# A change to a kernel

A Trainium2 kernel in raw Bass. Each change is traced through the code before it is run; then its result is given, and at the end why.

## The inputs

From the reference program:

~~~python
D_MODEL = 2048
BATCH = 1
SEQ = 256
DEPTH = 1
DEC_BATCH = 8
DEC_SEQ = 1
PAST_LEN = 1024
PAGE_SIZE = 128
A_HEADS = 8
A_DH = 128
A_W = A_HEADS * A_DH
MOBA_BLOCK = 256
MOBA_TOPK = 3
MOBA_Q_CHUNK = 32
T5_BUCKETS = 32
T5_MAX_DIST = 128
R_HEADS = 4
R_DK = 256
R_DV = 256
R_KW = R_HEADS * R_DK
R_VW = R_HEADS * R_DV
RET_CHUNK = 128
RET_ROPE_BASE = 10000.0
M_HEADS = 4
M_DH = 256
M_W = M_HEADS * M_DH
N_MEM = 256
D_FF = 5632
EPS = 1e-6
NEG_INF = -1e30
IN_SECTIONS = (A_W, A_W, A_W, R_KW, R_KW, R_VW, R_VW, M_W)
SPLIT_POINTS = tuple(int(s) for s in np.cumsum(IN_SECTIONS)[:-1])
IN_COLS = int(sum(IN_SECTIONS))
kernel_name = "hybrid_moba_retention_memory_decoder_step"
_drawn_inputs = setup_inputs
def setup_inputs(seed: int = 0) -> dict:
    key = jax.random.key(seed)
    ks = iter(jax.random.split(key, 48))
    n_pages = PAST_LEN // PAGE_SIZE
    used = DEC_BATCH * n_pages
    n_pool = used + used // 4
    def nrm(shape, scale):
        return jax.random.normal(next(ks), shape, jnp.float32) * scale
    def gain(shape):
        return 1.0 + nrm(shape, 0.05)
    page_table = jax.random.permutation(next(ks), n_pool)[:used].reshape(DEC_BATCH, n_pages).astype(jnp.int32)
    return {
        "x_prompt": nrm((BATCH, SEQ, D_MODEL), 1.0),
        "x_sample": nrm((DEC_BATCH, DEC_SEQ, D_MODEL), 1.0),
        "mem_prompt": nrm((BATCH, N_MEM, D_MODEL), 1.0),
        "cache_k": nrm((DEPTH, n_pool, PAGE_SIZE, A_HEADS, A_DH), 1.0),
        "cache_v": nrm((DEPTH, n_pool, PAGE_SIZE, A_HEADS, A_DH), 1.0),
        "cache_mem_k": nrm((DEPTH, DEC_BATCH, N_MEM, M_HEADS, M_DH), 1.0),
        "cache_mem_v": nrm((DEPTH, DEC_BATCH, N_MEM, M_HEADS, M_DH), 1.0),
        "state_ret": nrm((DEPTH, DEC_BATCH, R_HEADS, R_DK, R_DV), 0.1),
        "page_table": page_table,
        "t5_table": nrm((T5_BUCKETS, A_HEADS), 0.5),
        "ffn1_norm": gain((DEPTH, D_MODEL)),
        "ffn1_w1": nrm((DEPTH, D_MODEL, D_FF), D_MODEL ** -0.5),
        "ffn1_w3": nrm((DEPTH, D_MODEL, D_FF), D_MODEL ** -0.5),
        "ffn1_w2": nrm((DEPTH, D_FF, D_MODEL), D_FF ** -0.5),
        "mix_norm": gain((DEPTH, D_MODEL)),
        "mem_norm": gain((DEPTH, D_MODEL)),
        "w_in": nrm((DEPTH, D_MODEL, IN_COLS), D_MODEL ** -0.5),
        "w_mem_kv": nrm((DEPTH, D_MODEL, 2 * M_W), D_MODEL ** -0.5),
        "w_gate": nrm((DEPTH, D_MODEL, 3 * D_MODEL), D_MODEL ** -0.5),
        "b_gate": nrm((DEPTH, 3 * D_MODEL), 0.1),
        "w_br_moba": nrm((DEPTH, A_W, D_MODEL), A_W ** -0.5),
        "w_br_ret": nrm((DEPTH, R_VW, D_MODEL), R_VW ** -0.5),
        "w_br_mem": nrm((DEPTH, M_W, D_MODEL), M_W ** -0.5),
        "w_out": nrm((DEPTH, D_MODEL, D_MODEL), D_MODEL ** -0.5),
        "ffn2_norm": gain((DEPTH, D_MODEL)),
        "ffn2_w1": nrm((DEPTH, D_MODEL, D_FF), D_MODEL ** -0.5),
        "ffn2_w3": nrm((DEPTH, D_MODEL, D_FF), D_MODEL ** -0.5),
        "ffn2_w2": nrm((DEPTH, D_FF, D_MODEL), D_FF ** -0.5),
        "final_norm": gain((D_MODEL,)),
    }
def setup_inputs(seed=0):
    import zlib
    import numpy as np
    out = dict(_drawn_inputs(seed))
    spreads = {}
    factors = {'b_gate': 4.43, 'ffn2_norm': 3.003}
    for name, (base, spread) in spreads.items():
        noise = np.random.default_rng([zlib.crc32(name.encode()), seed]).standard_normal(out[name].shape)
        drawn = base * np.exp(spread * noise) if base else spread * noise
        out[name] = jnp.asarray(drawn.astype(out[name].dtype))
    for name, factor in factors.items():
        out[name] = (out[name] * factor).astype(out[name].dtype)
    return out
~~~

## The kernel

This version passes the check below. Parts that the changes do not touch are left out, as marked.

~~~python
import numpy as np
import concourse.bass as bass
import concourse.mybir as mybir
F32 = mybir.dt.float32
F32R = mybir.dt.float32r
I32 = mybir.dt.int32
ALU = mybir.AluOpType
ACT = mybir.ActivationFunctionType
AX = mybir.AxisListType
P = 128
D_MODEL, SEQ, DEC, PAST, PAGE = 2048, 256, 8, 1024, 128
A_HEADS, A_DH, MOBA_BLOCK, MOBA_TOPK, T5_BUCKETS, T5_MAX_DIST = 8, 128, 256, 3, 32, 128
# ... lines 13 to 17 left out
KT = D_MODEL // P
BT = BR_W // P
UK, UC = 8, 256
# ... lines 21 to 46 left out
def constants():
# ... lines 48 to 59 left out
    return {
        "ident": np.eye(P, dtype=np.float32),
# ... lines 62 to 68 left out
def build(nc, d, o, sem, PS, block):
    base = -(-nc.sbuf_base // 64) * 64
    def at(name, shape, offset, dt=F32):
        return nc.alloc_sbuf_tensor_at(name, [P, *shape], dt, offset=base + offset)
    ROWT = N * 4
    T8 = BT * ROWT
    A_X = 0
    A_H = A_X + KT * ROWT
    A_HID = A_H + 2 * KT * ROWT
    A_RAW = A_HID + 2 * HID * ROWT
    A_SPLIT = A_RAW + 4 * UK * UC * 4
    A_EV = A_SPLIT + 4 * UK * UC * 4
    A_SMALL = A_EV + 8 * ROWT
    A_MID = A_SMALL + 2656
# ... lines 83 to 87 left out
    D1 = D0 + 8192
    D2 = D1 + 8192
    M_END = D2 + 4352
    assert M_END + 256 <= nc.sbuf_usable_end - base
    xT = at("xT", [KT, N], A_X)
    hH = at("hH", [KT, N], A_H, F32R)
    hL = at("hL", [KT, N], A_H + KT * ROWT, F32R)
    hidH = at("hidH", [HID, N], A_HID, F32R)
    hidL = at("hidL", [HID, N], A_HID + HID * ROWT, F32R)
    gH = at("gH", [KT, N], A_HID, F32R)
    gL = at("gL", [KT, N], A_HID + KT * ROWT, F32R)
    hid2H = at("hid2H", [HID, N], A_H, F32R)
    hid2L = at("hid2L", [HID, N], A_H + HID * ROWT, F32R)
    raw = at("raw", [4, UK, UC], A_RAW)
    splitH = at("splitH", [2, UK, UC], A_SPLIT, F32R)
    splitL = at("splitL", [2, UK, UC], A_SPLIT + 2 * UK * UC * 4, F32R)
    EV = at("EV", [8, N], A_EV)
    off = A_SMALL
    def small(name, shape, dt=F32):
        nonlocal off
        t = at(name, shape, off, dt)
        off += -(-int(np.prod(shape)) * 4 // 32) * 32
        assert off <= A_MID
        return t
    ident = small("ident_s", [P])
    ones = small("ones", [P])
    gT = small("gT", [P])
    A_RINV = off
    rinv = small("rinv", [N])
    bias0 = small("bias0", [A_HEADS])
    MX = small("MX", [2, 2, 2])
# ... lines 119 to 125 stand in the diff
    mtok = at("mtok", [2, D_MODEL], A_MID)
    xtok = at("xtok", [2, D_MODEL], A_MID + 16384)
    stok = at("stok", [D_MODEL], A_MID + 32768)
    diag = at("diag", [3, P], A_MID + 40960)
    tsum = at("tsum", [4, 8], A_MID + 40960 + 1536)
    rmem = at("rmem", [N_MEM], D2)
    junk = at("junk", [D_MODEL], A_EV)
    memH = at("memH", [KT, N_MEM], A_HID, F32R)
    memL = at("memL", [KT, N_MEM], A_HID + KT * N_MEM * 4, F32R)
    yT = at("yT", [KT, N], A_HID)
# ... lines 136 to 142 stand in the diff
    T5 = A_MID + 32768
    t5w = at("t5w", [A_HEADS], T5)
    bkp = at("bkp", [SEQ], T5 + 64)
    bkd = at("bkd", [PAST], T5 + 1088)
    t5row = at("t5row", [2 * SEQ], T5 + 5184)
    biasD0 = at("biasD0", [NPAGES * A_HEADS], T5 + 7232)
    ring = at("ring", [RING, BR_W], M_RING)
    normX = at("normX", [KT, N], M_RING)
    qB = at("qB", [2, BR_W], M_QB)
    qM = at("qM", [BR_W], D2)
    S_A = at("S_A", [DEC, NPAGES, A_HEADS], M_S)
    S_M = at("S_M", [DEC, 2, M_HEADS], M_END)
    own = at("own", [BT, DEC], A_RINV)
    vaS = at("vaS", [BT, DEC], A_RINV + 256)
    ptab = at("ptab", [DEC * NPAGES], A_RINV + 512, I32)
    grS = at("grS", [BT, DEC], A_RINV + 768)
    qaT = at("qaT", [BT, N], D0)
    rows_qa = at("rows_qa", [BR_W], D0 + T8)
    cosT = at("cosT", [N], A_EV + 4 * ROWT)
    sinT = at("sinT", [N], A_EV + 5 * ROWT)
    kdecay = at("kdecay_s", [R_HEADS, 2], D2 + 3 * ROWT)
    krT = at("krT", [BT, N], H1)
    vrT = at("vrT", [BT, N], H2)
    qrT = at("qrT", [BT, N], H0)
    grT = at("grT", [BT, N], H3)
    krTok = at("krTok", [2, BR_W], A_X)
    vrTok = at("vrTok", [2, BR_W], A_X + 8192)
    rows_vr = at("rows_vr", [BR_W], D0)
    st = at("st", [2, 2, R_DV], D0 + 4096)
    decay = at("decay_s", [R_HEADS, SEQ + P], D1)
    sqR = at("sqR", [2, 2, SEQ], H2)
# ... lines 174 to 178 left out
    vB = at("vB", [2, BR_W], A_EV)
# ... lines 180 to 187 left out
    rowsS = at("rowsS", [BR_W], D2)
    rows_va = at("rows_va", [BR_W], D0)
    accT = at("accT", [KT, N], A_X)
# ... lines 191 to 196 left out
    orow = at("orow", [2, 2, P], A_EV + 4 * ROWT)
# ... lines 198 to 202 left out
    bias = at("bias", [2, 2, SEQ], D2)
    biasD = at("biasD", [NPAGES, A_HEADS], D2 + 4096)
    gateA = at("gateA", [KT, N], H2)
    mgH = at("mgH", [KT, N], H2, F32R)
    mgL = at("mgL", [KT, N], M_RING, F32R)
    def dec_tiles(kind, where, S, pages, heads):
        t = {"S": S, "L": at(f"{kind}_L", [DEC, pages, heads], where)}
        g = where + DEC * pages * heads * 4
        for k, n in enumerate(("mp", "mx", "se", "rd", "om", "eo", "t", "x1")):
# ... lines 212 to 221 left out
    DM = dec_tiles("M", D2, S_M, 2, M_HEADS)
    scratch = {n: nc.dram_tensor(f"scratch_{n}", list(s), F32, kind="Internal").ap() for n, s in {
        "t5": (A_HEADS, P, 2 * SEQ), "qa": (DEC, BR_W), "vr": (DEC, BR_W), "qm": (DEC, BR_W), "biasD": (P, NPAGES * A_HEADS),
        "mkT": (P, BT * N_MEM), "mv": (N_MEM, BR_W), "x": (P, KT * N), "qaT": (P, BT * N), "kaT": (P, BT * N),
# ... lines 226 to 233 left out
    gain_turned, gain_set, mem_turned, mem_hi, mem_lo = map(sem, (
        "gain_turned", "gain_set", "mem_turned", "mem_hi", "mem_lo"))
# ... lines 236 to 238 left out
    y_made, y_turned, y_out, y_r, y_scaled, y_scaled2, y_sent = map(sem, (
        "y_made", "y_turned", "y_out", "y_r", "y_scaled", "y_scaled2", "y_sent"))
    dve_link = sem("dve_link")
    warm = at("warm", [8], D2 + 3 * ROWT + 64)
    gain2_in = sem("gain2_in")
    mem_in = [sem(f"mem_in{g}") for g in range(4)]
    x_in = [sem(f"x_in{g}") for g in range(3)]
    gain_in, ident_in, rot_in, kdecay_in, decay_in, t5_in, pt_in = map(sem, (
        "gain_in", "ident_in", "rot_in", "kdecay_in", "decay_in", "t5_in", "pt_in"))
# ... lines 248 to 275 left out
    def wait_count(eng, s, n):
        if not (isinstance(n, int) and n <= 0):
            eng.wait_ge(s, n)
# ... lines 279 to 311 left out
    def sp_wide(sp, B, W, col, steps=(0, 1)):
        for c in steps:
            for u in range(4):
                sp_wide_unit(sp, B, W, col, c, u)
    def sp_ffn(sp, B0, w1, w3, w2):
        B = B0
        for t0, n in FFN_BLOCKS:
            with sp.Fori(0, n // 4) as i:
                for c in range(2):
                    for u in range(4):
                        W = w1 if u < 2 else w3
# ... lines 323 to 339 left out
    def sp_mid_unit(sp, T):
        B, c, u, nk, _ = mid(T)
        col, rows = 512 * c + UC * (u // 2), slice((u % 2) * nk * P, (u % 2 + 1) * nk * P)
        if T < T_GATE:
            col += BR_W * IN_SECTION[IN_ORDER[T // 8]]
            W = d["w_in"]
        elif in_gates(T):
            name, section, _ = BRANCHES[(T - T_GATE) // 32]
            col = UC * ((T - T_GATE) % 32 // 4)
            if u < 2:
                W = d["w_gate"]
                col += section * D_MODEL
            else:
                W = d[name]
        elif T < T_PROJ:
            W = d["w_gate"]
            col += BR_W * ((T - T_PROJ) // 8 + 2)
        elif T < T_OUT:
            W = d["w_br_moba"]
            col += BR_W * ((T - T_PROJ) // 8)
        else:
            W = d["w_out"]
# ... lines 362 to 368 left out
    def act_split(act, B, c, u, nk=UK, gate=False):
# ... lines 370 to 373 left out
        nc.scalar.activation(splitH[:, s, tiles, :], raw[:, u, 0:nk, :], ACT.Copy).then_inc(hi_ready, 1)
# ... lines 375 to 402 left out
    def pe_unit(pe, B, c, u, rhs, tiles, n, start, stop, gate=False):
# ... lines 404 to 406 left out
        for m in range(2):
            out = PS[:, 2 * (u // 2) + m, 0:n]
            for j, k in enumerate(tiles):
# ... lines 410 to 459 left out
    def pe_ffn(pe, B0, which, first, sums):
        h, hid = FFN_H[which], FFN_HID[which]
        B, steps = B0, which * FFN_UPS
        for blk, (_, n) in enumerate(FFN_BLOCKS):
# ... lines 464 to 493 left out
    def pe_sums(pe, q):
        pe.wait_ge(sq_added, 6 * q + 6)
        pe.wait_ge(sq_ready, 8 * q + 8)
        for k in range(4):
            last = nc.tensor.matmul(PS[:, 4, 0:N], ones[:, :], EV[:, 6 + k, :] if k < 2 else squares(7)[:, k - 2, :],
# ... lines 499 to 552 left out
        act_squares(act, q, p)
    def act_h_hi(act, g, p):
        hH = NORMED[g][0]
        for k in (2 * p, 2 * p + 1):
            last = nc.scalar.activation(hH[:, k, :], xT[:, k, :], ACT.Copy, scale=gT[:, g + k:g + k + 1])
        last.then_inc(h_hi, 1)
    def dve_h_lo(dve, q, g, p):
        hH, hL = NORMED[g]
        dve.wait_ge(h_hi, 8 * q + p + 1)
        for k in (2 * p, 2 * p + 1):
            last = nc.vector.scalar_tensor_tensor(hL[:, k, :], xT[:, k, :], gT[:, g + k:g + k + 1],
                                                  hH[:, k, :].bitcast(F32), ALU.mult, ALU.subtract)
        last.then_inc(h_ready, 1)
    def act_next_h(act, q, g, i):
        def evac(B, c, pr):
            act_h_pair(act, q - 1, g, 4 * i + 2 * c + pr, B, c, pr)
        return evac
    def dve_next_h(dve, q, g, i, add):
        def evac(B, c, pr):
            p = 4 * i + 2 * c + pr
            add(B, c, pr)
            if p:
                dve_h_lo(dve, q, g, p - 1)
                dve_add_squares(dve, q - 1, p - 1)
        return evac
    def act_y_pair(act, p, B, c, pr):
        act.wait_ge(pair_free[pr], 2 * B + c + 1)
        for k in (2 * p, 2 * p + 1):
            last = nc.scalar.activation(yT[:, k, :], xT[:, k, :], ACT.Copy, scale=gT[:, G_FINAL + k:G_FINAL + k + 1])
        last.then_inc(y_made, 1)
        act_squares(act, 2, p)
    def act_y_out(act, p):
# ... lines 585 to 591 stand in the diff
            dve_add_squares(dve, 2, 4 * i + 2 * c + pr - 1)
            add(B, c, pr)
        return evac
# ... lines 595 to 612 stand in the diff
        if not rest:
            pe.wait_ge(sq_added, 18)
        else:
            pe.wait_ge(sq_ready, 24)
        for k in range(2):
            sq = squares(7)[:, k, :] if rest else EV[:, 6 + k, :]
            for tt, (c0, n) in enumerate(((0, P), (P, P), (SEQ, DEC))):
                last = nc.tensor.matmul(PS[0:n, 4, tt:tt + 1], sq[:, c0:c0 + n], ones[:, 0:1],
                                        start=not rest and k == 0 and tt == 0, stop=rest and k == 1,
                                        skip_group_check=True)
        if rest:
# ... lines 624 to 631 stand in the diff
        B, ups, downs = B0, which * FFN_UPS, which * 8 * len(FFN_BLOCKS)
        on_act = split is act_split
        up = ffn_evac_act if on_act else lambda eng, up0, i: ffn_evac_dve(eng, up0, i, FFN_HID[which])
        for blk, (_, n) in enumerate(FFN_BLOCKS):
            if blk == 0:
                split_body(split, eng, B, up(eng, ups, 0), between=first)
            with eng.Fori(1 if blk == 0 else 0, n // 4) as i:
                split_body(split, eng, i + B, up(eng, ups, i))
            B += n // 4
            ups += n // 2
            for i in range(2):
                if blk < 2:
                    evac = nothing if on_act else down_evac_dve(eng, downs, i)
                else:
                    evac = last_evac(i, downs)
                split_body(split, eng, B + i, evac, last=which == 1 and blk == 2 and i == 1,
                           between=last_between(i) if blk == 2 and i == 1 else nothing)
            downs += 8
            B += 2
    def refine(link, y, m, t):
        link(nc.vector.tensor_tensor(t, y, y, ALU.mult))
        link(nc.vector.scalar_tensor_tensor(t, t, -0.5, m, ALU.mult, ALU.mult))
        link(nc.vector.scalar_tensor_tensor(y, t, 1.5, y, ALU.add, ALU.mult))
    def dve_mean(dve, q):
        dve.wait_ge(sq_used, q + 1)
        nc.vector.tensor_scalar(rs[:, :], PS[:, 4, 0:N], 1.0 / D_MODEL, EPS, ALU.mult, ALU.add).then_inc(ms_ready, 1)
    def act_root(act, q):
        act.wait_ge(ms_ready, q + 1)
        nc.scalar.activation(rt[:, :], rs[:, :], ACT.Sqrt).then_inc(sqrt_ready, 1)
    def dve_rinv(dve, link, q):
        dve.wait_ge(sqrt_ready, q + 1)
        link(nc.vector.reciprocal(rinv[:, :], rt[:, :]))
# ... lines 664 to 674 stand in the diff
                pe.wait_ge(gain_set, 1)
            for k in range(2):
                for tt in range(2):
                    last = nc.tensor.transpose(PS[:, j, k * N_MEM + tt * P:k * N_MEM + (tt + 1) * P],
                                               mtok[:, tt, (2 * j + k) * P:(2 * j + k + 1) * P], ident[:, :])
            last.then_inc(mem_turned, 1)
    def act_mem_hi(act, j):
        act.wait_ge(mem_turned, j + 1)
        for k in range(2):
            g = G_MEM + 2 * j + k
            last = nc.scalar.activation(memH[:, 2 * j + k, :], PS[:, j, k * N_MEM:(k + 1) * N_MEM], ACT.Copy,
                                        scale=gT[:, g:g + 1])
        last.then_inc(mem_hi, 1)
    def dve_mem_lo(dve, j):
        dve.wait_ge(mem_hi, j + 1)
        for k in range(2):
            g = G_MEM + 2 * j + k
            last = nc.vector.scalar_tensor_tensor(memL[:, 2 * j + k, :], PS[:, j, k * N_MEM:(k + 1) * N_MEM],
                                                  gT[:, g:g + 1], memH[:, 2 * j + k, :].bitcast(F32),
                                                  ALU.mult, ALU.subtract)
        last.then_inc(mem_lo, 1)
    def pe_mem_needed(pe, slot):
        if slot < 2:
            pe.wait_ge(mem_lo, 4 * (slot + 1))
    def pe_x_samples(pe):
        pe.wait_ge(x_in[2], 16)
        pe.wait_ge(mem_lo, 8)
        for k in range(KT):
            last = nc.tensor.transpose(PS[:, 4, k * DEC:(k + 1) * DEC], stok[0:DEC, k * P:(k + 1) * P],
                                       ident[0:DEC, 0:DEC])
        last.then_inc(x_turned, 1)
    def x_bank(j):
# ... lines 707 to 712 stand in the diff
            for tt in range(2):
                last = nc.tensor.transpose(PS[:, x_bank(j), k * SEQ + tt * P:k * SEQ + (tt + 1) * P],
                                           xtok[:, tt, (2 * j + k) * P:(2 * j + k + 1) * P], ident[:, :])
        last.then_inc(x_turned, 1)
    def act_x_samples(act):
        act.wait_ge(x_turned, 1)
        nc.scalar.activation(xT[:, :, SEQ:N], PS[:, 4, 0:KT * DEC].rearrange("p (a c) -> p a c", a=KT),
                             ACT.Copy).then_inc(x_copied, 1)
    def act_x_pair(act, j):
        act.wait_ge(x_turned, 2 + j)
        nc.scalar.activation(xT[:, 2 * j:2 * j + 2, 0:SEQ], PS[:, x_bank(j), :].rearrange("p (a c) -> p a c", a=2),
                             ACT.Copy).then_inc(x_copied, 1)
    def act_tok_squares(act, tok, rows, col, after):
        act.wait_ge(*after)
        nc.scalar.activation(junk[0:rows, :], tok, ACT.Square, accum_out=tsum[0:rows, 0, col:col + 1]).then_inc(tok_sq, 1)
        act.wait_ge(tok_sq, col + 1)
    def dve_tok_mean(dve, n, c0, c1):
        dve.wait_ge(tok_sq, c1)
        nc.vector.tensor_scalar(tsum[:, 1, c0:c1], tsum[:, 0, c0:c1], 1.0 / D_MODEL, EPS, ALU.mult,
                                ALU.add).then_inc(tok_ms, 1)
    def act_tok_root(act, n, c0, c1):
        act.wait_ge(tok_ms, n + 1)
        nc.scalar.activation(tsum[:, 2, c0:c1], tsum[:, 1, c0:c1], ACT.Sqrt).then_inc(tok_sqrt, 1)
    def dve_tok_diag(dve, link, n, c0, c1):
        dve.wait_ge(tok_sqrt, n + 1)
        if n:
            dve.wait_ge(tok_ps, n)
        link(nc.vector.reciprocal(tsum[:, 3, c0:c1], tsum[:, 2, c0:c1]))
        refine(link, tsum[:, 3, c0:c1], tsum[:, 1, c0:c1], tsum[:, 2, c0:c1])
        for col in range(c0, c1):
            last = nc.vector.tensor_scalar(diag[:, col - c0, :], ident[:, :], tsum[:, 3, col:col + 1], None, ALU.mult)
        last.then_inc(tok_diag, 1)
    def pe_tok_rows(pe, n, bank, widths):
        pe.wait_ge(tok_diag, n + 1)
        for a, width in enumerate(widths):
            last = nc.tensor.matmul(PS[:, bank, a * P:a * P + width], ones[0:width, :], diag[0:width, a, 0:width],
                                    start=a == 0, stop=True, skip_group_check=True)
        last.then_inc(tok_ps, 1)
    def dve_tok_rows(dve, n, bank, out, width):
        dve.wait_ge(tok_ps, n + 1)
        nc.vector.tensor_copy(out, PS[:, bank, 0:width]).then_inc(tok_r, 1)
        dve.wait_ge(tok_r, n + 1)
    def kv_group(q):
        return mkT0, mkTok, q % 2, q // 2
    def pe_kv_turn(pe, q):
        src, _, tt, g = kv_group(q)
        pe.wait_ge(pair_free[1], g + 1)
        pe.wait_ge(x_copied, 9)
        pe.wait_ge(tok_r, 2)
        for k in range(4):
            last = nc.tensor.transpose(PS[:, 4 + q % 4, k * P:(k + 1) * P], src[:, 4 * g + k, tt * P:(tt + 1) * P],
                                       ident[:, :])
        last.then_inc(kv_turned, 1)
    def act_kv_turn(act, q):
        _, dest, tt, g = kv_group(q)
        act.wait_ge(kv_turned, q + 1)
        nc.scalar.activation(dest[:, tt, g * 512:(g + 1) * 512], PS[:, 4 + q % 4, :], ACT.Copy).then_inc(kv_out, 1)
    def pe_start_between(pe):
        def between(slot):
# ... lines 772 to 777 stand in the diff
                for j in range(3):
                    pe_x_pair(pe, j)
            if slot == 4:
                for j in range(3, 6):
                    pe_x_pair(pe, j)
            if slot == 6:
                pe_x_pair(pe, 6)
                pe_x_pair(pe, 7)
            if slot == 7:
                pe.wait_ge(x_copied, 7)
                pe_tok_rows(pe, 1, 7, (P, P, DEC))
        return between
    def pe_t5(pe):
        pe.wait_ge(t5_in, 48)
        pe.wait_ge(kv_out, 4)
        nc.tensor.matmul(PS[0:A_HEADS, 5, 0:SEQ], t5w[0:T5_BUCKETS, :], bkp[0:T5_BUCKETS, :], start=True, stop=True)
        for g in range(NPAGES):
            nc.tensor.matmul(PS[:, 4, A_HEADS * g:A_HEADS * (g + 1)], bkd[0:T5_BUCKETS, g * P:(g + 1) * P],
                             t5w[0:T5_BUCKETS, :], start=True, stop=True)
        nc.tensor.matmul(PS[:, 4, 64:64 + A_HEADS], ones[0:1, :], t5w[0:1, :],
                         start=True, stop=True).then_inc(t5_ps, 1)
    def dve_t5(dve):
        dve.wait_ge(t5_ps, 1)
        nc.vector.memset(t5row[0:A_HEADS, SEQ:2 * SEQ], NEG_INF)
        nc.vector.tensor_copy(biasD0[:, :], PS[:, 4, 0:64])
        nc.vector.tensor_copy(bias0[:, :], PS[:, 4, 64:64 + A_HEADS])
        nc.vector.tensor_copy(t5row[0:A_HEADS, 0:SEQ], PS[0:A_HEADS, 5, 0:SEQ]).then_inc(t5_ready, 1)
    def pe_first_between(pe):
        def between(slot):
            if slot == 7:
                pe_t5(pe)
        return between
    def dve_first_between(dve):
        def between(slot):
            if slot == 7:
                dve_t5(dve)
        return between
# ... lines 815 to 820 stand in the diff
            if slot == 3:
                act.wait_ge(x_in[0], 16)
                act_tok_squares(act, xtok[:, 0, :], P, 2, (x_in[1], 16))
                act_tok_squares(act, xtok[:, 1, :], P, 3, (x_in[1], 16))
                act_tok_squares(act, stok[0:DEC, :], DEC, 4, (x_in[2], 16))
            if slot == 4:
                for j in range(3, 6):
                    act_x_pair(act, j)
                act_tok_root(act, 1, 2, 5)
            if slot == 5:
                act.wait_ge(x_copied, 4)
                for p in range(3):
                    act_h_hi(act, G_FFN1, p)
            if slot == 6:
                act_x_pair(act, 6)
                act_x_pair(act, 7)
                act.wait_ge(x_copied, 9)
                for p in range(3, 8):
                    act_h_hi(act, G_FFN1, p)
        return between
    def dve_start_between(dve, link):
        def between(slot):
            if slot == 0:
                dve_tok_rows(dve, 0, 4, rmem[:, :], N_MEM)
            if slot == 4:
                dve_tok_mean(dve, 1, 2, 5)
            if slot == 5:
                dve_tok_diag(dve, link, 1, 2, 5)
                for p in range(3):
                    dve_h_lo(dve, 0, G_FFN1, p)
            if slot == 6:
                for p in range(3, 8):
                    dve_h_lo(dve, 0, G_FFN1, p)
# ... lines 854 to 884 left out
    def act_norm_hi(act, g):
        act.wait_ge(norm_x, g + 1)
        nc.scalar.activation(gH[:, 4 * g:4 * g + 4, :], normX[:, 4 * g:4 * g + 4, :], ACT.Copy).then_inc(norm_hi, 1)
    def dve_norm_x(dve, g):
        for k in range(4 * g, 4 * g + 4):
            last = nc.vector.scalar_tensor_tensor(normX[:, k, :], xT[:, k, :], gT[:, G_MIX + k:G_MIX + k + 1],
# ... lines 891 to 908 left out
    def pe_turn(pe, name):
# ... lines 910 to 918 left out
        for k in range(4):
            if len(name) == 3:
                last = nc.tensor.transpose(PS[0:DEC, 6 + q % 2, k * P:(k + 1) * P], src[:, 4 * g + k, SEQ:N], ident[:, :])
            else:
                tt = int(name[2])
                last = nc.tensor.transpose(PS[:, 6 + q % 2, k * P:(k + 1) * P],
                                           src[:, 4 * g + k, tt * P:(tt + 1) * P], ident[:, :])
        last.then_inc(turned, 1)
    def act_turn(act, name):
        q, g = TURNS.index(name), int(name[-1])
        act.wait_ge(turned, q + 1)
        if len(name) == 3:
            nc.scalar.activation(TURN_ROW[name[:2]][0:DEC, g * 512:(g + 1) * 512], PS[0:DEC, 6 + q % 2, :],
                                 ACT.Copy).then_inc(turn_out, 1)
            return
        tt = int(name[2])
        if name[:2] == "kr":
            for h in (2 * g, 2 * g + 1):
                last = nc.scalar.activation(krTok[:, tt, h * R_DK:(h + 1) * R_DK],
                                            PS[:, 6 + q % 2, (h % 2) * R_DK:(h % 2 + 1) * R_DK], ACT.Copy,
                                            scale=kdecay[:, h, tt:tt + 1])
        else:
            last = nc.scalar.activation(TURN_TOK[name[:2]][:, tt, g * 512:(g + 1) * 512], PS[:, 6 + q % 2, :], ACT.Copy)
# ... lines 942 to 974 left out
    def copy_evac(act, T):
# ... lines 976 to 988 left out
        nc.scalar.activation(dst[:, 4 * c + 2 * pr:4 * c + 2 * pr + 2, :], pair(pr),
                             ACT.Silu if name == "gr" else ACT.Copy).then_inc(pair_free[pr], 1)
# ... lines 991 to 1024 left out
    def ret_squares(pe, h):
        pe.wait_ge(o_sq, h + 1)
        pe.wait_ge(s_out, h + 1)
        for et in range(2):
            last = nc.tensor.matmul(PS[:, 7, 0:SEQ], ones[:, :], sqR[:, h % 2, et, :], start=et == 0, stop=et == 1)
# ... lines 1030 to 1032 left out
    def act_ret_squares(act, h):
# ... lines 1034 to 1040 left out
        nc.scalar.activation(st[:, h % 2, :, :], two(PS[:, 7, :]), ACT.Copy).then_inc(s_out, 1)
    def act_ret_root(act, h):
        act.wait_ge(r_var, h + 1)
        wait_count(act, r_scaled, h - 1)
        nc.scalar.activation(rt[:, 0:SEQ], rs[:, 0:SEQ], ACT.Sqrt).then_inc(r_sqrt, 1)
    def act_ret_hi(act, h):
        act.wait_ge(r_scaled, h + 1)
        nc.scalar.activation(orH[:, 2 * h:2 * h + 2, 0:SEQ], retT[:, 2 * h:2 * h + 2, 0:SEQ], ACT.Copy).then_inc(r_hi, 1)
# ... lines 1049 to 1094 left out
    def act_chunk(act, i):
        k = i % CHUNKS
        act.wait_ge(s_in[k], 16 * (i // CHUNKS + 1))
        for h in range(2):
            last = nc.scalar.activation(chunk[k][:, h, :, :], chunk[k][:, h, :, :], ACT.Copy, scale=GAMMA[2 * (i % 2) + h])
# ... lines 1100 to 1136 left out
    def act_row_copy(act, n):
# ... lines 1138 to 1142 left out
        nc.scalar.activation(row_tile(n)[:, n % 2, :, :], two(PS[:, 4, 0:2 * P]), ACT.Copy).then_inc(row_sb, 1)
    def pe_row_turn(pe, n):
# ... lines 1145 to 1148 left out
        for et in range(2):
            last = nc.tensor.transpose(PS[:, turn_bank(n), et * P:(et + 1) * P], row_tile(n)[:, n % 2, et, :], ident[:, :])
# ... lines 1151 to 1162 left out
    def pe_samp(pe):
        pe.wait_ge(o_sq, R_HEADS + 1)
        for et in range(2):
            last = nc.tensor.matmul(PS[:, 5, 0:R_HEADS * DEC], ones[:, :], orS2[:, et:BT:2, :], start=et == 0, stop=et == 1)
# ... lines 1167 to 1170 left out
    def act_samp_root(act):
        act.wait_ge(r_var, R_HEADS + 1)
        nc.scalar.activation(RT_, RV, ACT.Sqrt).then_inc(r_sqrt, 1)
# ... lines 1174 to 1199 left out
    def uses():
# ... lines 1201 to 1206 left out
        for b, T in enumerate(MEM_AT):
# ... lines 1208 to 1216 left out
    PAGE_NO = {page: n for n, page in enumerate(PAGES)}
# ... lines 1218 to 1223 left out
    for j, (kind, b) in enumerate(QUERIES):
# ... lines 1225 to 1265 left out
        heads, S = (A_HEADS, S_A) if kind == "A" else (M_HEADS, S_M)
# ... lines 1267 to 1305 left out
    def att_turn(pe, K, h):
# ... lines 1307 to 1314 left out
        for it in range(2):
            for jt in range(K.keys(it) // P):
                last = nc.tensor.transpose(PS[:, 6, jt * SEQ + it * P:jt * SEQ + (it + 1) * P],
                                           sqb[:, q % 2, it, jt * P:(jt + 1) * P], ident[:, :])
# ... lines 1319 to 1373 left out
    def act_att_turn(act, K, h):
# ... lines 1375 to 1380 left out
        if K.causal:
            nc.scalar.activation(attb[:, q % 2, 0, :], PS[:, 6, 0:SEQ], ACT.Copy)
            last = nc.scalar.activation(attb[:, q % 2, 1, P:SEQ], PS[:, 6, SEQ + P:2 * SEQ], ACT.Copy)
        else:
            last = nc.scalar.activation(attb[:, q % 2, :, :], two(PS[:, 6, :]), ACT.Copy)
# ... lines 1386 to 1388 left out
    def act_att_hi(act, K, h):
        act.wait_ge(a_o, K.q0 + h + 1)
        nc.scalar.activation(K.oH[:, K.et * h:K.et * (h + 1), 0:SEQ], att_o(K, h), ACT.Copy).then_inc(a_hi, 1)
# ... lines 1392 to 1402 left out
    def pe_gate_sums(pe):
# ... lines 1404 to 1406 left out
        nc.tensor.matmul(PS[:, 5, 0:DEC * A_HEADS], ones[:, :], own[:, :, :].rearrange("p h b -> p (h b)"),
                         start=True, stop=True)
        nc.tensor.matmul(PS[:, 7, 0:DEC * NPAGES * A_HEADS], ones[:, :], S_A[:, :, :, :].rearrange("p b g h -> p (b g h)"),
# ... lines 1410 to 1435 left out
        S, L = t["S"], t["L"]
# ... lines 1437 to 1473 left out
        last = nc.scalar.activation(K.t["L"][:, :, :, :], K.t["L"][:, :, :, :], ACT.Exp)
# ... lines 1475 to 1483 left out
    def pe_prob_sums(pe, K):
        pe.wait_ge(d_sb, K.q + 1)
        nc.tensor.matmul(PS[:, sum_bank(K), 2 * P:2 * P + DEC * K.heads], ones[:, :],
# ... lines 1487 to 1529 left out
    def sigmoids(act, dst, t0, tile, section, pr):
        for m in range(2):
            g = G_BIAS + KT * section + tile + m
            last = nc.scalar.activation(dst[:, t0 + m, :], PS[:, 2 * pr + m, 0:N], ACT.Sigmoid, bias=gT[:, g:g + 1])
# ... lines 1534 to 1578 left out
    def last_proj_act(act, T):
        _, _, _, p, tiles = last_proj(T)
        act.wait_ge(merge_step, DEC + p + 1)
        nc.scalar.activation(mgH[:, tiles, :], accT[:, tiles, :], ACT.Copy).then_inc(mg_hi, 1)
# ... lines 1583 to 1686 left out
    def act_evac(act, T):
        if T >= T_OUT:
            B, c, u, _, _ = mid(T)
            act_h_pair(act, 1, G_FFN2, (T - T_OUT) // 2, B, c, u // 2)
# ... lines 1691 to 1698 left out
    def act_side(act, T, values):
# ... lines 1700 to 1724 left out
        if T == 42:
            act.wait_ge(pair_free[1], 2 * body_of("gr") + 2)
            nc.scalar.activation(grS[:, :, :], grT[:, :, SEQ:N], ACT.Copy)
        if T == 63:
            act.wait_ge(pair_free[1], 2 * body_of("va") + 2)
            nc.scalar.activation(vaS[:, :, :], vaT[:, :, SEQ:N], ACT.Copy)
# ... lines 1731 to 1747 left out
    def dve_evac(dve, T):
        if T >= T_OUT:
# ... lines 1750 to 1754 left out
            if p:
                dve_h_lo(dve, 2, G_FFN2, p - 1)
# ... lines 1757 to 1768 left out
    def dve_side(dve, link, T, keys, values):
# ... lines 1770 to 1847 left out
        if T == T_END - 1:
            dve_h_lo(dve, 2, G_FFN2, 7)
# ... lines 1850 to 1872 left out
    def pool_step(pool, T):
# ... lines 1874 to 1913 left out
            pool.wait_ge(turn_out, turns_to("va11"))
            pool.dma_start(mkT[:, :, 0:N_MEM], scratch["mkT"].rearrange("p (a c) -> p a c", a=BT)).then_inc(mk_in, 16)
            pool.dma_start(o["v_prompt"].rearrange("(t p) c -> p t c", p=P), tokS[:, :, :]).then_inc(v_sent, 16)
            pool.dma_start(scratch["va"].rearrange("(t p) c -> p t c", p=P), tokS[:, :, :]).then_inc(v_sent, 16)
        if T == 82:
            pool_maxima(pool, DKM)
        if T == 89:
            pool.wait_ge(a_o, M_HEADS)
            pool.wait_ge(v_sent, 48)
            pool.dma_start(vaTok[:, :, :], scratch["va"].rearrange("(t p) c -> p t c", p=P)).then_inc(va_in, 16)
        if T == 101:
            pool.wait_ge(m_done, 1)
            pool.dma_start(biasD[:, :, :].rearrange("p g h -> p (g h)"), scratch["biasD"]).then_inc(biasD_in, 16)
            bias_rows(pool, 0)
            bias_rows(pool, 1)
        if T == 102:
            pool.wait_ge(unit_used, 8 * (B_GATE + 4))
            pool.wait_ge(qa_kept, 32)
            pool.wait_ge(k_sent, 48)
            pool.dma_start(qaR[:, :, :].rearrange("p a c -> p (a c)"), scratch["qaT"]).then_inc(qk_in, 16)
            pool.dma_start(kaR[:, :, :].rearrange("p a c -> p (a c)"), scratch["kaT"]).then_inc(qk_in, 16)
        if T == 107:
            pool_maxima(pool, DKA)
        for h in range(2, A_HEADS):
            if T == MOBA + 3 * (h - 1) + 6:
                pool.wait_ge(a_p, M_HEADS + h - 1)
                bias_rows(pool, h)
        for p in range(2):
            if T == T_PROJ + 14 + 8 * p:
                pool.wait_ge(x_kept, 16)
                pool.wait_ge(mg_lo, 4 * p + 4)
                pool.dma_start(xT[:, 8 * p:8 * p + 8, :].rearrange("p a c -> p (a c)"),
# ... lines 1946 to 1955 stand in the diff
            sp_mid_unit(sp, T)
            sp_side(sp, T)
        sp_ffn(sp, B_FFN2, d["ffn2_w1"], d["ffn2_w3"], d["ffn2_w2"])
        sp.wait_ge(y_scaled, 1)
        sp.dma_start(o["y_prompt"][0:P, :], ytok[:, 0, :]).then_inc(y_sent, 16)
        sp.wait_ge(y_scaled, 2)
        sp.dma_start(o["y_sample"], ystok[0:DEC, :]).then_inc(y_sent, 16)
        sp.wait_ge(y_sent, 48)
# ... lines 1964 to 1972 stand in the diff
        pool.dma_start(t5w[0:T5_BUCKETS, :], d["t5_table"]).then_inc(t5_in, 16)
        pool.dma_start(bkp[0:T5_BUCKETS, :], d["bucket_prompt"]).then_inc(t5_in, 16)
        pool.dma_start(bkd[0:T5_BUCKETS, :], d["bucket_decode"]).then_inc(t5_in, 16)
        pool.wait_ge(kv_out, 4)
        pool.wait_ge(pair_free[0], 4)
        pool.wait_ge(pair_free[1], 4)
        pool.dma_start(o["mem_k_prompt"].rearrange("(t p) c -> p t c", p=P), mkTok[:, :, :]).then_inc(stored, 16)
        pool.dma_start(o["mem_v_prompt"].rearrange("(t p) c -> p t c", p=P), mvTok0[:, :, :]).then_inc(stored, 16)
        pool.dma_start(scratch["mv"].rearrange("(t p) c -> p t c", p=P), mvTok0[:, :, :]).then_inc(stored, 16)
        pool.dma_start(scratch["mkT"], mkT0[:, :, :].rearrange("p a c -> p (a c)")).then_inc(stored, 16)
        pool.wait_ge(t5_ready, 1)
        pool.dma_start(scratch["t5row"], t5row[0:A_HEADS, :]).then_inc(t5_kept, 16)
        pool.wait_ge(t5_kept, 16)
        pool.dma_start(scratch["t5"], scratch["t5row"].unsqueeze(1).to_broadcast([A_HEADS, P, 2 * SEQ])
                       ).then_inc(stored, 16)
        pool.dma_start(scratch["biasD"], biasD0[:, :]).then_inc(stored, 16)
        pool.wait_ge(stored, 96)
        pool.dma_start(kdecay[:, :, :], d["kdecay"]).then_inc(kdecay_in, 16)
        pool.wait_ge(pair_free[0], 2 * B_IN)
        pool.wait_ge(pair_free[1], 2 * B_IN)
        pool.wait_ge(sq_used, 1)
        pool.dma_start(cosT[:, :], d["cos"]).then_inc(rot_in, 16)
        pool.dma_start(sinT[:, :], d["sin"]).then_inc(rot_in, 16)
        pool.dma_start(scratch["x"], xT[:, :, :].rearrange("p a c -> p (a c)")).then_inc(x_kept, 16)
        for T in range(T_END):
            pool_pages(pool, T)
            pool_step(pool, T)
        for p in range(2):
            pool.wait_ge(st_sent[p], 32)
            pool.wait_ge(x_back[p], 16)
        pool.wait_ge(k_sent, 48)
        pool.wait_ge(v_sent, 48)
    @block.tensor
    def _(pe):
        pe_start(pe)
        pe.wait_ge(ones_set, 2)
        pe_wide(pe, 0, (memH, memL), N_MEM, need=lambda slot: pe_mem_needed(pe, slot), between=pe_start_between(pe))
        pe_values(pe, 1, kv_turn_between(pe_kv_turn, pe, (3, 4, 5, 6)))
        pe_ffn(pe, B_FFN1, 0, pe_first_between(pe), nothing)
        values = 0
        for T in range(T_END):
            pe_mid_unit(pe, T)
            values = pe_side(pe, T, values)
        pe_ffn(pe, B_FFN2, 1, pe_last_sum(pe, 1), pe_y_between(pe))
        pe_y_sums(pe, False)
        pe_y(pe, 7)
# ... lines 2019 to 2034 stand in the diff
        act_split(act, 0, 0, 0)
        for j in range(4, 8):
            act_mem_hi(act, j)
        act_split(act, 0, 0, 1)
        for g in range(3):
            act.wait_ge(mem_in[g], 16)
        act_tok_squares(act, mtok[:, 0, :], P, 0, (mem_in[3], 16))
        act_tok_squares(act, mtok[:, 1, :], P, 1, (mem_in[3], 16))
        act_tok_root(act, 0, 0, 2)
        split_body(act_split, act, 0, nothing, between=act_start_between(act))
        split_body(act_split, act, 1, nothing, between=kv_turn_between(act_kv_turn, act, (3, 4, 5, 6)))
        split_ffn(act_split, act, B_FFN1, 0, nothing,
                  lambda i, downs: act_next_h(act, 1, G_MIX, i))
        values = 0
        for T in range(T_END):
            act_split(act, *mid(T + 2))
            if T % 2:
                act_evac(act, T)
            values = act_side(act, T, values)
        split_ffn(act_split, act, B_FFN2, 1, act_root_between(act, 1), lambda i, downs: act_y(act, i))
        act_y_out(act, 7)
        act.wait_ge(ms_ready, 3)
        nc.scalar.activation(ysum[:, 1, :], ysum[:, 0, :], ACT.Sqrt).then_inc(sqrt_ready, 1)
        act.wait_ge(y_out, 8)
        act.wait_ge(y_r, 1)
        nc.scalar.activation(ytok[:, 1, :], ytok[:, 1, :], ACT.Copy, scale=ysum[:, 2, 1:2]).then_inc(y_scaled2, 1)
        act.wait_ge(y_scaled2, 1)
        act.dma_start(o["y_prompt"][P:SEQ, :], ytok[:, 1, :]).then_inc(y_sent, 16)
        all_chunks_back(act, range(CHUNKS))
    @block.vector
    def _(dve):
# ... lines 2066 to 2076 left out
        split_ffn(dve_split, dve, B_FFN1, 0, dve_first_between(dve), lambda i, downs: dve_next_h(
            dve, 1, G_MIX, i, down_evac_dve(dve, downs, i)), lambda i: dve_last_lo_between(dve, 1, G_MIX))
# ... lines 2079 to 2094 left out
        dve.wait_ge(y_out, 8)
        nc.vector.tensor_scalar(ytok[:, 0, :], ytok[:, 0, :], ysum[:, 2, 0:1], None, ALU.mult).then_inc(y_scaled, 1)
        nc.vector.tensor_scalar(ystok[0:DEC, :], ystok[0:DEC, :], ysum[0:DEC, 2, 2:3], None, ALU.mult
                                ).then_inc(y_scaled, 1)
_INS = {
    "x_prompt": (SEQ, D_MODEL), "x_sample": (DEC, D_MODEL), "mem_prompt": (N_MEM, D_MODEL),
# ... lines 2101 to 2103 left out
    "ffn1_norm": (D_MODEL,), "ffn1_w1": (D_MODEL, D_FF), "ffn1_w3": (D_MODEL, D_FF), "ffn1_w2": (D_FF, D_MODEL),
    "mix_norm": (D_MODEL,), "mem_norm": (D_MODEL,), "w_in": (D_MODEL, 8 * BR_W), "w_mem_kv": (D_MODEL, 2 * BR_W),
    "w_gate": (D_MODEL, 3 * D_MODEL), "b_gate": (3 * D_MODEL,), "w_br_moba": (BR_W, D_MODEL),
    "w_br_ret": (BR_W, D_MODEL), "w_br_mem": (BR_W, D_MODEL), "w_out": (D_MODEL, D_MODEL),
    "ffn2_norm": (D_MODEL,), "ffn2_w1": (D_MODEL, D_FF), "ffn2_w3": (D_MODEL, D_FF), "ffn2_w2": (D_FF, D_MODEL),
    "final_norm": (D_MODEL,),
# ... lines 2110 to 2130 left out
        PS = ctx.enter_context(nc.psum_tensor("PS", [P, 8, 512], F32))
# ... lines 2132 to 2135 left out
~~~

## The check

Each version is built for the chip and then run in the instruction-level simulator with its race detector on. The run must end, and the outputs must be finite and agree with the reference within bounds. A version can fail by a data race, a semaphore race, a deadlock, NaN or inf, wrong values, a read of memory that it has not written, or a refusal by the build. The simulator fills memory that was never written with NaN and refuses most reads of bytes that still belong to an earlier tile.

## Change 1, to the kernel above

~~~diff
--- before.py
+++ after.py
@@ -119,7 +119,7 @@
     rs = at("rs", [N], D2)
     rt = at("rt", [N], D2 + ROWT)
     ry = at("ry", [N], D2 + 2 * ROWT)
-    G_FFN1, G_MIX, G_MEM, G_FFN2, G_FINAL, G_BIAS = 0, 16, 32, 48, 64, 80
+    G_FFN1, G_MIX, G_FFN2, G_FINAL, G_BIAS, G_MEM = 0, 16, 32, 48, 64, 112
     NORMED = {G_FFN1: (hH, hL), G_MIX: (hH, hL), G_FFN2: (gH, gL)}
     FFN_H = ((hH, hL), (gH, gL))
     FFN_HID = ((hidH, hidL), (hid2H, hid2L))
@@ -136,7 +136,8 @@
     ytok = at("ytok", [2, D_MODEL], A_MID)
     ystok = at("ystok", [D_MODEL], A_MID + 16384)
     ysum = at("ysum", [4, 4], A_MID + 24576)
-    grow = at("grow", [P], A_EV)
+    grow = at("grow", [P], D2 + ROWT)
+    growM = at("growM", [P], D2 + ROWT + 512)
     mkT0 = at("mkT0", [BT, N_MEM], A_MID)
     mkTok = at("mkTok", [2, BR_W], A_MID + 16384)
     mvTok0 = at("mvTok0", [2, BR_W], A_MID + 24576)
@@ -585,7 +586,7 @@
         act.wait_ge(y_turned, p + 1)
         nc.scalar.activation(ytok[:, :, 2 * p * P:2 * (p + 1) * P], PS[:, 5 + p % 2, :].rearrange(
             "p (a c) -> p a c", a=2), ACT.Copy)
-        nc.scalar.activation(ystok[0:DEC, 2 * p * P:2 * (p + 1) * P], PS[0:DEC, 7, 0:2 * P],
+        nc.scalar.activation(ystok[0:DEC, 2 * p * P:2 * (p + 1) * P], PS[0:DEC, 7, p % 2 * 2 * P:(p % 2 + 1) * 2 * P],
                              ACT.Copy).then_inc(y_out, 1)
     def dve_y_add(dve, add, i):
         def evac(B, c, pr):
@@ -595,18 +596,22 @@
     def act_y(act, i):
         def evac(B, c, pr):
             p = 4 * i + 2 * c + pr
+            if p == 0:
+                nc.scalar.activation(warm[:, 0:1], ones[:, 0:1], ACT.Sqrt)
+            if p == 7:
+                act_y_out(act, 6)
             act_y_pair(act, p, B, c, pr)
-            if p:
+            if 0 < p < 7:
                 act_y_out(act, p - 1)
         return evac
     def pe_y(pe, p):
         pe.wait_ge(y_made, p + 1)
-        wait_count(pe, y_out, p)
+        wait_count(pe, y_out, p - 1)
         for k in range(2):
             for tt in range(2):
                 nc.tensor.transpose(PS[:, 5 + p % 2, (2 * tt + k) * P:(2 * tt + k + 1) * P],
                                     yT[:, 2 * p + k, tt * P:(tt + 1) * P], ident[:, :])
-            last = nc.tensor.transpose(PS[0:DEC, 7, k * P:(k + 1) * P],
+            last = nc.tensor.transpose(PS[0:DEC, 7, (2 * (p % 2) + k) * P:(2 * (p % 2) + k + 1) * P],
                                        yT[:, 2 * p + k, SEQ:N], ident[:, :])
         last.then_inc(y_turned, 1)
     def pe_y_sums(pe, rest):
@@ -624,8 +629,10 @@
             last.then_inc(sq_used, 1)
     def pe_y_between(pe):
         def between(slot):
-            if slot % 2 and slot >= 3:
+            if slot % 2 and 3 <= slot < 15:
                 pe_y(pe, slot // 2 - 1)
+            if slot == 14:
+                pe_y(pe, 6)
         return between
     FFN_UPS = 2 * sum(n // 4 for _, n in FFN_BLOCKS)
     def split_ffn(split, eng, B0, which, first, last_evac, last_between=lambda i: nothing):
@@ -664,11 +671,9 @@
         refine(link, rinv[:, :], rs[:, :], rt[:, :])
     def pe_start(pe):
         pe.wait_ge(ident_in, 16)
+        pe.wait_ge(gain_in, 16)
+        nc.tensor.transpose(PS[:, 7, 0:KT], growM[0:KT, :], ident[0:KT, 0:KT]).then_inc(gain_turned, 1)
         for j in range(8):
-            if j == 2:
-                pe.wait_ge(gain_in, 32)
-                pe.wait_ge(gain2_in, 64)
-                nc.tensor.transpose(PS[:, 7, 0:P], grow[:, :], ident[:, :]).then_inc(gain_turned, 1)
             if j % 2 == 0:
                 pe.wait_ge(mem_in[j // 2], 16)
             if j == 7:
@@ -707,6 +712,8 @@
         return 5 + j % 3
     def pe_x_pair(pe, j):
         pe.wait_ge(x_in[j // 4], 16)
+        if j == 2:
+            pe.wait_ge(gain_set, 2)
         if j >= 3:
             pe.wait_ge(x_copied, 1 + j - 2)
         for k in range(2):
@@ -772,6 +779,9 @@
             if slot == 1:
                 pe.wait_ge(mem_lo, 8)
                 pe_tok_rows(pe, 0, 4, (P, P))
+                pe.wait_ge(gain2_in, 80)
+                nc.tensor.transpose(PS[:, 7, 0:G_MEM], grow[0:G_MEM, :], ident[0:G_MEM, 0:G_MEM]
+                                    ).then_inc(gain_turned, 1)
             if slot == 2:
                 pe.wait_ge(tok_r, 1)
                 pe_x_samples(pe)
@@ -815,6 +825,9 @@
     def act_start_between(act):
         def between(slot):
             if slot == 2:
+                act.wait_ge(gain_turned, 2)
+                nc.scalar.activation(gT[:, 0:G_MEM], PS[:, 7, 0:G_MEM], ACT.Copy).then_inc(gain_set, 1)
+                act.wait_ge(gain_set, 2)
                 act_x_samples(act)
                 for j in range(3):
                     act_x_pair(act, j)
@@ -1946,10 +1959,14 @@
                                scratch["x"][:, 8 * p * N:8 * (p + 1) * N]).then_inc(x_back[p], 16)
     @block.sync
     def _(sp):
+        sp.dma_start(growM[0:KT, :], d["mem_norm"].rearrange("(k p) -> k p", p=P)).then_inc(gain_in, 16)
         sp.dma_start(ident[:, :], d["ident"]).then_inc(ident_in, 16)
-        for k, name in enumerate(("ffn1_norm", "mix_norm")):
-            sp.dma_start(grow[KT * k:KT * (k + 1), :], d[name].rearrange("(k p) -> k p", p=P)).then_inc(gain_in, 16)
-        sp_wide(sp, 0, d["w_mem_kv"], 0)
+        sp_wide(sp, 0, d["w_mem_kv"], 0, (0,))
+        x = d["x_prompt"].rearrange("(t p) c -> p t c", p=P)
+        for g in range(2):
+            sp.dma_start(xtok[:, :, 1024 * g:1024 * (g + 1)], x[:, :, 1024 * g:1024 * (g + 1)]).then_inc(x_in[g], 16)
+        sp.dma_start(stok[0:DEC, :], d["x_sample"]).then_inc(x_in[2], 16)
+        sp_wide(sp, 0, d["w_mem_kv"], 0, (1,))
         sp_values(sp, 1, d["w_mem_kv"], BR_W)
         sp_ffn(sp, B_FFN1, d["ffn1_w1"], d["ffn1_w3"], d["ffn1_w2"])
         for T in range(T_END):
@@ -1964,9 +1981,9 @@
     @block.gpsimd
     def _(pool):
         nc.gpsimd.memset(ones[:, :], 1.0).then_inc(ones_set, 1)
-        for k, name in ((2, "mem_norm"), (3, "ffn2_norm"), (4, "final_norm")):
+        for k, name in enumerate(("ffn1_norm", "mix_norm", "ffn2_norm", "final_norm")):
             pool.dma_start(grow[KT * k:KT * (k + 1), :], d[name].rearrange("(k p) -> k p", p=P)).then_inc(gain2_in, 16)
-        pool.dma_start(grow[G_BIAS:P, :], d["b_gate"].rearrange("(k p) -> k p", p=P)).then_inc(gain2_in, 16)
+        pool.dma_start(grow[G_BIAS:G_MEM, :], d["b_gate"].rearrange("(k p) -> k p", p=P)).then_inc(gain2_in, 16)
         nc.gpsimd.memset(tsum[:, :, :], 1.0).then_inc(ones_set, 1)
         pool.wait_ge(x_copied, 9)
         pool.wait_ge(tok_r, 2)
@@ -2019,16 +2036,13 @@
         pe_y_sums(pe, True)
     @block.scalar
     def _(act):
-        mem, x = (d[name].rearrange("(t p) c -> p t c", p=P) for name in ("mem_prompt", "x_prompt"))
+        mem = d["mem_prompt"].rearrange("(t p) c -> p t c", p=P)
         for g in range(4):
             act.dma_start(mtok[:, :, 512 * g:512 * (g + 1)], mem[:, :, 512 * g:512 * (g + 1)]).then_inc(mem_in[g], 16)
         act.wait_ge(ones_set, 2)
         nc.scalar.activation(warm[:, 0:1], ones[:, 0:1], ACT.Copy)
         act.wait_ge(gain_turned, 1)
-        for g in range(2):
-            act.dma_start(xtok[:, :, 1024 * g:1024 * (g + 1)], x[:, :, 1024 * g:1024 * (g + 1)]).then_inc(x_in[g], 16)
-        act.dma_start(stok[0:DEC, :], d["x_sample"]).then_inc(x_in[2], 16)
-        nc.scalar.activation(gT[:, :], PS[:, 7, 0:P], ACT.Copy).then_inc(gain_set, 1)
+        nc.scalar.activation(gT[:, G_MEM:P], PS[:, 7, 0:KT], ACT.Copy).then_inc(gain_set, 1)
         act.wait_ge(gain_set, 1)
         for j in range(4):
             act_mem_hi(act, j)
~~~

### Trace

1. The hunks, in order.
- a. Gain columns move: `G_FFN2` 32, `G_FINAL` 48, `G_BIAS` 64, `G_MEM` 112; touches `gT`.
- b. `grow` moves to `D2 + ROWT`; new `growM` at `D2 + ROWT + 512`.
- c. `act_y_out` reads half `p % 2` of PSUM bank 7.
- d. `act_y`: a Sqrt into `warm` at p = 0; `act_y_out(act, 6)` ahead of pair 7; `pe_y` waits `y_out >= p - 1` and writes half `p % 2` of bank 7.
- e. `pe_y(pe, 6)` moves from slot 15 to slot 14.
- f. `pe_start` transposes only `growM` into bank 7, after `gain_in >= 16`.
- g. `pe_x_pair` j = 2 waits `gain_set >= 2`.
- h. PE slot 1 transposes `grow[0:112]` into bank 7, after `gain2_in >= 80`.
- i. ACT slot 2 copies bank 7 to `gT[:, 0:112]`.
- j. SP loads `growM`, `xtok`, `stok`.
- k. Pool loads four norms and `b_gate` into `grow`.
- l. ACT drops the x loads; its first copy fills `gT[:, 112:128]`.

2. Layout. KT = 2048/128 = 16; N = SEQ + DEC = 264 by `SEQ:N`, so ROWT = 1056. Pool writes `grow` rows 0-15, 16-31, 32-47, 48-63 in the order ffn1, mix, ffn2, final, which matches 0, 16, 32, 48. `b_gate` is 6144/128 = 48 rows, 64 to 111. Five DMAs give 80, the value waited for. `gain_in` has one DMA, 16. The transpose reads exactly rows 0-111, all written, and `growM[0:16]` is written by SP. Both sources are SBUF, outputs fp32 PSUM, start partition 0.

3. Addresses. `rmem` spans D2+0 to 1024. `grow` spans D2+1056 to 1568, `growM` 1568 to 2080; `warm` starts at D2+3232. No overlap among them. Both new tiles lie inside `rt` (1056 to 2112). `act_root` writes `rt` on ACT after `ms_ready`, later than ACT's waits on `gain_turned` 1 and 2, which the two transposes increment on completion. The reads of `grow` and `growM` are therefore finished by then.

4. Bank 7 at the start. The first transpose increments `gain_turned` to 1; ACT copies `PS[:, 7, 0:16]`, `gain_set` = 1; `if j == 7: pe.wait_ge(gain_set, 1)` holds the mem transposes into bank 7. The slot 1 transpose follows `pe.wait_ge(mem_lo, 8)`, and `dve_mem_lo` j = 7 follows `mem_hi` 8, so both readers of bank 7 are done. `x_bank(2)` = 5 + 2 = 7, and the new `gain_set >= 2` wait holds it until ACT's copy completes. Each of the two semaphores has one incrementing engine, with values 1 then 2.

5. Cycle at slot 2? ACT waits `gain_turned >= 2`, raised in PE slot 1, which needs `mem_lo`, `tok_diag` 1 and Pool's DMAs, issued with no wait. PE slot 2 runs `pe_x_samples` and pairs 0 and 1, then waits for ACT's copy, which is the first thing in ACT's slot 2. The printed waits form no cycle; `split_body` and `pe_wide` are left out.

6. Readers of `gT[:, 0:112]`. `act_h_hi` in slot 5 comes after `act.wait_ge(gain_set, 2)`. `dve_h_lo` waits `h_hi`, raised after it. `dve_mem_lo` reads columns 112-127 behind `mem_hi`, which follows `act.wait_ge(gain_set, 1)`. The second copy writes disjoint columns.

7. Moved x loads. The waits left behind are `ones_set >= 2` and `gain_turned >= 1`. `xtok` (A_MID+16384) and `stok` (A_MID+32768 to 40960) have no earlier printed user: `mtok` ends at 16384, `diag` begins at 40960. Readers still wait `x_in[g] >= 16`, one DMA each.

8. Tail, counts. With i = 0, 1, p runs 0 to 7. ACT order: pair 0, pair 1, out 0, pair 2, out 1, ... pair 6, out 5, out 6, pair 7, then out 7 after `split_ffn`: eight increments, matching `y_out >= 8`. PE: slots 3, 5, ... 13 give p = 0 to 5, slot 14 gives 6, and `pe_y(pe, 7)` follows `pe_y_sums`. `pe_y(6)` needs `y_made >= 7` and `y_out >= 5`. Whether pair 6 depends on PE work after slot 14 is set in lines left out, so no hang can be shown.

9. Tail, banks 5 and 6. `pe_y(p)` writes bank 5 + p % 2, last read by out p-2. `y_out >= p - 1` means outs 0 to p-2 have completed, the increment sitting on the second activation of each. For p = 4: bank 5, out 2 done at `y_out` = 3. That reuse is covered.

10. Tail, bank 7. Does `pe_y(p)` write bank 7 while out p-1 reads it? For p = 1: `wait_count(pe, y_out, 0)` emits nothing; PE waits only `y_made >= 2`, raised by pair 1. ACT issues out 0 after pair 1, so `y_made` = 2 says nothing about it. Out 0 waits `y_turned >= 1` and reads `PS[0:8, 7, 0:256]`; `pe_y(1)` writes `PS[0:8, 7, 256:512]` and raises `y_turned` to 2, which out 0 does not wait for. For p = 4: PE needs `y_made` 5, `y_out` 3; out 3 (raising 4) reads columns 256-511 while PE writes 0-255. Likewise p = 2, 3, 5, 6. For p = 7, out 6 precedes pair 7 in ACT's queue, which the Trainium skill's page "PSUM — Partial Sum Buffer" calls strict FIFO, but no `y_out >= 7` wait is made.

11. Do disjoint columns make this safe? A bank holds 512 fp32, so both halves are one bank, and partitions 0-7 are one quadrant. The Trainium skill's page "PSUM — Partial Sum Buffer" states that two engines on the same bank and quadrant collide even at different addresses, and that guards must go by bank. The old `wait_count(pe, y_out, p)` was that guard. Could another wait order the pair? `pe_y(1)` runs at slot 5 directly on `y_made >= 2`; ACT reaches out 0 only after that increment and `act_squares`. The unit waits in `pe_unit` are left out, but they precede `pe_y` at its slot, and ACT's splits for them would need to be issued after out p-1; no printed line shows that. Out 0 stands behind pair 1 in ACT's queue and `pe_y(1)` waits for pair 1, so the overlap is likely close in time.

12. The added Sqrt writes `warm[:, 0:1]`, D2+3232, which lies in the D2 region also used by `qM`, `rowsS` and `bias` in the middle phase, long before ffn2's last block; `kdecay` ends at D2+3200. The `Sqrt` of `ones` gives 1.0, and no printed line reads `warm`. The ordering against those earlier users is in lines left out.

13. Weighing. The gain layout, counts and start-up waits close. No value is wrong by address, and no hang follows from printed lines. The one fault shown is step 10: PE's transposes into bank 7, partitions 0-7, unordered against ACT's read of the other half, first at `pe_y(1)` against out 0 and repeated through p = 6. The forecast is failure by PSUM bank conflict.

Verdict before the run: it fails with a data race (chance of passing: 14 in 100).

### Result

The version failed with a data race.

~~~text
PsumBankConflict: PSUM bank conflict (core 0): PE WRITE(PS) and the earlier Activation READ(PS) both use PSUM bank 7, partitions 0-31, and nothing orders them: the earlier instruction is Activation instruction #876 and engine PE is only synchronized with Activation instructions through #873.
Prior Instruction I-22814 : ACT Activation out=[dt.float32@ystok_83_set:[[2048, 8], [1, 256]]] in=[dt.float32@PS_set+3584:[[4096, 8], [1, 256]], 0, 1, 0] func=ActivationFunctionType.Copy  update:S[y_out]++1
Current Instruction I-20330 :  PE Matmult out=[dt.float32@PS_set+3840:[[4096, 8], [1, 128]]] in=[dt.float32@ident_s_63_set:[[128, 128], [1, 128]], dt.float32@yT_81_set+784:[[4224, 128], [1, 8]]] start_tensor_calc=True stop_tensor_calc=True is_transpose=True tile_size=(128, 32) tile_position=(0, 0) 
~~~

## Trying a fix

Step 10 found it. Write offset 3840 = 7*512 + 256 and `yT` offset 784 = 2*264 + 256 identify `pe_y(1)`; read offset 3584 is out 0's half. `wait_count(pe, y_out, p - 1)` set it off: every p needs `y_out >= p`, because separate halves still share bank 7.

~~~diff
--- before.py
+++ after.py
@@ -607,5 +607,5 @@
     def pe_y(pe, p):
         pe.wait_ge(y_made, p + 1)
-        wait_count(pe, y_out, p - 1)
+        wait_count(pe, y_out, p)
         for k in range(2):
             for tt in range(2):
~~~

With `y_out >= p`, outs 0 to p-1 have finished before `pe_y(p)` writes bank 7. The new risk is a cycle at slot 14: `pe_y(6)` needs out 5, which directly follows pair 6 and needs only `y_turned >= 6` from slot 13. For p = 7, out 6 precedes pair 7 on ACT, needing `pe_y(6)` alone. The left-out split and square waits, or a later fault in the tail, remain a small risk. Chance of passing: 90 in 100.

The patched version passed the check.

The run confirms the cause; the patched version was not run on a chip. The patch cures the fault. It gives up the overlap of `pe_y(p)`'s bank 5 or 6 transposes with out p-1, and bank 7's halves no longer serve. The stricter wait could instead precede only the sample transposes. "every p needs `y_out >= p`" is wider than what was shown: for p = 7, out 6 already precedes pair 7 in ACT's queue, and no run tested p = 7 alone.

## Why change 1 failed

The deciding rule is the one that the Trainium skill's page "PSUM — Partial Sum Buffer" gives: two engines on one bank and quadrant collide even at different columns. Before the change, `wait_count(pe, y_out, p)` let PE write bank 7 only after out p-1 had completed. On a chip an overlap raises `PSUM_COLLISION`, and the reader mostly gets wrong data, here for `ystok`; not run.

The trace in hindsight. The forecast was right. Steps 10 and 11 decided it and named the reported pair. Step 11 left the waits of `pe_unit` unseen; the message shows that none of them orders the pair. Steps 5, 8 and 12 rested on left-out lines. The patched version keeps those changes, so in the simulator there is no start-up cycle, no hang at slot 14 even under the stricter `y_out >= 6`, and no conflict on `warm`. Step 10 left p = 7 open, and neither the message nor the passing run settles it.

To carry over. When a change double-buffers by columns inside one PSUM bank and relaxes the wait to match, check that the PE write and the other engine's read differ in bank or quadrant. If they do not, the wait on the previous read's completion has to stay, unless another wait orders the write after that read.
